# A change to a kernel

A Trainium2 kernel in Tile. Each change is traced through the code before it is run; then its result is given, and at the end why.

## The inputs

From the reference program:

~~~python
D_MODEL = 1024
BATCH = 1
SEQ = 256
DEPTH = 2
HEAD_DIM = 64
BRANCH_WIDTH = D_MODEL
N_BRANCH = 3
SSM_INNER = BRANCH_WIDTH
SSM_HEAD_DIM = 64
SSM_HEADS = SSM_INNER // SSM_HEAD_DIM
SSM_GROUPS = 4
SSM_HEADS_PER_GROUP = SSM_HEADS // SSM_GROUPS
SSM_STATE = 128
SSM_CONV_DIM = SSM_INNER + 2 * SSM_GROUPS * SSM_STATE
CONV_WIDTH = 4
SSD_CHUNK = 128
SWA_HEADS = BRANCH_WIDTH // HEAD_DIM
SWA_KV_HEADS = 4
SWA_GROUP = SWA_HEADS // SWA_KV_HEADS
SWA_WINDOW = 128
SWA_BLOCK = 128
FOX_HEADS = BRANCH_WIDTH // HEAD_DIM
FOX_BLOCK = 128
ROPE_THETA = 10000.0
NORM_EPS = 1e-6
IN_SIZES = (SSM_CONV_DIM, SSM_INNER, SSM_HEADS,
            SWA_HEADS * HEAD_DIM, SWA_KV_HEADS * HEAD_DIM, SWA_KV_HEADS * HEAD_DIM, BRANCH_WIDTH,
            FOX_HEADS * HEAD_DIM, FOX_HEADS * HEAD_DIM, FOX_HEADS * HEAD_DIM, FOX_HEADS, BRANCH_WIDTH,
            N_BRANCH * D_MODEL)
N_IN = sum(IN_SIZES)
DEPTH_2 = 1
MEM_LEN = 256
SSM_WIDTH = 512
SSM_GROUP = 16
SSM_STATE_2 = 64
def setup_inputs(seed=0):
    out = dict(first_inputs(seed))
    for name, value in second_inputs(seed + 1).items():
        if name != "x":
            out[name + "_2"] = value
    return out
def setup_inputs(seed=0):
    import zlib
    import numpy as np
    out = dict(_drawn_inputs(seed))
    spreads = {}
    factors = {'sinks': 3.731,
     'g_mem_2': 8.0,
     'lam_re_2': 64.0,
     'log_dt_2': 173.504,
     'c_im_2': 28.816,
     'g_q_2': 26.126,
     'g_k_2': 35.378,
     'g_qm_2': 6.594,
     'g_km_2': 7.961,
     'b_group_2': 52.976,
     'b_expert_2': 36.951,
     'lam_im_2': 8.0,
     'b_re_2': 8.0,
     'b_im_2': 8.0,
     'c_re_2': 8.0,
     'w_glu_2': 4.385,
     'g_ffn_2': 6.909}
    for name, (base, spread) in spreads.items():
        noise = np.random.default_rng([zlib.crc32(name.encode()), seed]).standard_normal(out[name].shape)
        drawn = base * np.exp(spread * noise) if base else spread * noise
        out[name] = __import__('jax').numpy.asarray(drawn.astype(out[name].dtype))
    for name, factor in factors.items():
        out[name] = (out[name] * factor).astype(out[name].dtype)
    return out
~~~

## The kernel

This version passes the check below. Parts that the changes do not touch are left out, as marked.

~~~python
import math
from contextlib import ExitStack, contextmanager
import numpy as np
import concourse.bass as bass
import concourse.tile as tile
from concourse import mybir
from concourse._compat import with_exitstack
import concourse._compat as _compat
def _warn_once_fixed(msg, *args, **kwargs):
    kwargs.pop("level", None)
_compat.warn_once_per_call_stack = _warn_once_fixed
_compat.log.warn_once_per_call_stack = _warn_once_fixed
# ... lines 13 to 25 left out
RAWX, RAWE = 4, 2
HP = 60
# ... lines 28 to 41 left out
def host_consts():
# ... lines 43 to 56 left out
    inv = np.float32(10000.0) ** (-np.arange(0, 64, 2, dtype=np.float32) / np.float32(64))
    ang = (pos[:, None] * inv[None, :]).astype(np.float32)
    c["rope"] = np.stack([np.cos(ang), np.sin(ang)]).astype(np.float32)
    inv2 = (1.0 / (np.float32(10000.0) ** (np.arange(0, 64, 2, dtype=np.float32) / np.float32(64)))).astype(np.float32)
    c["inv"] = inv2[None, :]
# ... lines 62 to 74 left out
    OFF2[_n] = _o
    _o += _s
# ... lines 77 to 93 stand in the diff
"""
TWO_PI = 6.283185
def bcast_rows(ap, n, p=128):
    return bass.AP(tensor=ap.tensor, offset=ap.offset, ap=[[0, p], [1, n]])
@with_exitstack
def tile_model(ctx: ExitStack, tc: tile.TileContext, I: dict, out: bass.AP):
    nc = tc.nc
    V, S, G, T = nc.vector, nc.scalar, nc.gpsimd, nc.tensor
    const = ctx.enter_context(tc.tile_pool(name="const", bufs=1))
# ... lines 103 to 109 stand in the diff
    lay = phase.enter_context(ExitStack())
    lc = lay.enter_context(tc.tile_pool(name="lc", bufs=1))
    common = {"th", "P", "PT", "cva", "cvt", "rstd", "rstd3", "ss", "nm", "es", "lsum"}
    def wtile(shape, dt, name, bufs=2):
        return (scope[0] if name in common else scope[-1]).tile(shape, dt, name=name, bufs=bufs)
    @contextmanager
    def scoped(name):
        with tc.tile_pool(name=name, bufs=2) as p:
            scope.append(p)
            yield
            scope.pop()
    def mm(o, l, r, start, stop):
        T.matmul(o, l, r, start=start, stop=stop)
    x = const.tile([128, 2, 1024], F32, name="x")
    ident = const.tile([128, 128], F32, name="ident")
    row0 = const.tile([128, 1024], F32, name="rowb", bufs=1)
    with tc.high_priority(100000):
        nc.sync.dma_start(x[:, 0], I["x"][0, 0:128, :])
        nc.sync.dma_start(row0, bcast_rows(I["norm_w"][0], 1024))
# ... lines 129 to 144 left out
        masks = wtile([128, 3, 128], F32, name="th")
# ... lines 146 to 157 left out
    halves = [(lambda: wp.tile([128, 2, 512], F32R, name="whi", bufs=WHI),
               lambda: wp.tile([128, 2, 512], F32R, name="wlo", bufs=WLO))]
    wcount, scount, share, knob = [0], [0], [SH1], [0]
# ... lines 161 to 173 left out
    def wsplit(raw, n):
        scount[0] += 1
        hi, lo = (f() for f in halves[scount[0] % len(halves)])
# ... lines 177 to 180 left out
    def packed(ps, raw, xT):
        hi, lo = (w.rearrange("p a (b n) -> p (a b) n", b=4) for w in wsplit(raw, 512))
# ... lines 183 to 187 left out
    def proj_tok(xT, src, c0, n, evict, KT=8):
        hv = wload(src, c0, n, KT)
        ps = [psum.tile([128, 512], F32, name="proj", bufs=3) for _ in range(2)]
        for i, (hi, lo) in enumerate(hv):
# ... lines 192 to 202 left out
    def proj_fm(xT, src, c0, n, evict, KT=8):
        for b0 in range(0, n // 128, 2):
            ps = [psum.tile([128, 512], F32, name="proj", bufs=3) for _ in range(2)]
            for k0 in range(0, KT, 4):
                hi, lo = (w.rearrange("p a (b n) -> p (a b) n", n=256)
                          for w in wpiece4(src, k0, c0 + b0 * 128))
                xh, xl = xT[k0 // 4]
                for b in range(2):
                    cs = slice(b * 128, b * 128 + 128)
# ... lines 212 to 223 left out
    def proj_plain(xf, src, c0, n, evict, KT=8):
        ps = [psum.tile([128, 512], F32, name="proj", bufs=3) for _ in range(2)]
        for k0 in range(0, KT, 2):
# ... lines 227 to 237 left out
    def unit(claim=False, dt=F32):
        u = act.tile([128, 1024], dt, name="u", bufs=16)
        if claim:
            G.memset(u[:, 0:1].bitcast(F32), 0.0)
        return u
# ... lines 243 to 245 left out
        hi, lo = half
        tt = slice(t * 128, t * 128 + 128)
        ps = psum.tile([128, 4, 128], F32, name="tp", bufs=2)
# ... lines 249 to 262 left out
        S.activation(dst, xt, AF.Square, accum_out=ss)
        r = rstd_of(ss, 1, 1024)
        V.scalar_tensor_tensor(dst, xt, r[:, 0:1], w_ap, op0=OP.mult, op1=OP.mult)
    def load_row(ap, n, name="rowb", bufs=1):
        w = (const.tile if name == "rowb" else wtile)([128, n], F32, name=name, bufs=bufs)
        nc.sync.dma_start(w, bcast_rows(ap, n))
        return w
# ... lines 270 to 280 left out
        th = wtile([128, 512], F32, name="th")
        S.activation(th, ps, AF.Tanh, scale=0.5)
        V.scalar_tensor_tensor(th, th, 1.0, ps, op0=OP.add, op1=OP.mult)
# ... lines 284 to 293 left out
        nh = len(heads)
        sc = psum.tile([128, 512], F32, name="sc", bufs=2)
# ... lines 296 to 306 left out
        P = wtile([128, 512], F32, name="P", bufs=2)
# ... lines 308 to 314 left out
        tp = psum.tile([128, 4, 128], F32, name="tp", bufs=2)
# ... lines 316 to 327 left out
    def layer(l):
# ... lines 329 to 359 left out
            a_ = wtile([128, 256], F32, name="cva")
            q_ = wtile([128, 256], F32, name="cva")
# ... lines 362 to 379 left out
            tp = psum.tile([128, 4, 128], F32, name="tp", bufs=2)
# ... lines 381 to 388 left out
            cw = wtile([128, 5, 16], F32, name="cw", bufs=1)
# ... lines 390 to 393 left out
            tp = psum.tile([128, 4, 128], F32, name="tp", bufs=2)
# ... lines 395 to 436 left out
                a = wtile([128, 256], F32, name="cva")
# ... lines 438 to 454 left out
                tp = psum.tile([128, 4, 128], F32, name="tp", bufs=2)
# ... lines 456 to 461 left out
        def a_ssd(c, t):
# ... lines 463 to 465 left out
                    ps = psum.tile([128, 512], F32, name="sc", bufs=2)
# ... lines 467 to 473 left out
            for h0 in range(8 * c, 8 * c + 8, nh):
                ps = psum.tile([128, 512], F32, name="sc", bufs=2)
                pw = ps.rearrange("p (h b l) -> p h b l", h=nh, b=t + 1)
                M = wtile([128, 512], F32, name="P", bufs=2)
# ... lines 478 to 487 left out
                E = G if knob[0] and (h0 // nh) % knob[0] == knob[0] - 1 else V
# ... lines 489 to 500 left out
            sq = wtile([128, 512], F32, name="th")
# ... lines 502 to 518 left out
        def rope(dst, src, t, nh):
# ... lines 520 to 522 left out
            u = wtile([128, 512], F32, name="th")
            uv = u[:, :nh * 32].rearrange("p (h d) -> p h d", h=nh)
            E = G if knob[0] else V
# ... lines 526 to 531 left out
        def b_rope(t):
# ... lines 533 to 540 left out
            qr = unit()
# ... lines 542 to 546 left out
                tp = psum.tile([128, 4, 128], F32, name="tp", bufs=2)
# ... lines 548 to 550 left out
            tp = psum.tile([128, 4, 128], F32, name="tp", bufs=2)
# ... lines 552 to 575 left out
        def z(i, c):
# ... lines 577 to 581 left out
            proj_tok(xT, W, OFF1["abc"[i] + "z"] + 512 * c, 512, lambda t, ps: mul_silu2(y[:, t], ps))
# ... lines 583 to 586 left out
        def gate(i, c):
            gb = load_row(I["gate_bias"][l, i, 512 * c:512 * c + 512], 512, name="gb", bufs=2)
# ... lines 589 to 592 left out
            proj_tok(xT, W, OFF1["gates"] + 1024 * i + 512 * c, 512, ev_g)
        def pr(i, c):
            if "m" not in Q:
                Q["m"] = merged_tiles()
            cs, gt, first = slice(512 * c, 512 * c + 512), gts[i, c], ("m", c) not in Q
            E = G if knob[0] else V
            Q["m", c] = True
            def ev_p(t, ps):
                m = Q["m"][t][:, cs]
                if first:
                    V.scalar_tensor_tensor(m, gt[:, t], 1.0, ps, op0=OP.add, op1=OP.mult)
                else:
                    V.scalar_tensor_tensor(gt[:, t], gt[:, t], 1.0, ps, op0=OP.add, op1=OP.mult)
# ... lines 606 to 612 stand in the diff
        for t in range(2):
            for c in range(2):
                tsplit(merged[t][:, 512 * c:512 * c + 512], t, pair[c], scale=0.5)
        return pair
    def layer_out(l, pair):
        for c in range(2):
            cs = slice(512 * c, 512 * c + 512)
# ... lines 620 to 632 stand in the diff
        V.tensor_scalar(nn, nn, -MAGIC, None, op0=OP.add)
        c1 = 6.28125
        c2 = float(np.float32(round((2 * math.pi - c1) * 2 ** 21) / 2 ** 21))
        c3 = 2 * math.pi - c1 - c2
# ... lines 637 to 658 stand in the diff
        V.tensor_scalar(ph, p, MAGIC, -MAGIC, op0=OP.add, op1=OP.add)
        V.tensor_sub(p, p, ph)
# ... lines 661 to 667 stand in the diff
        w = unit()
        n = w[:, 0:512]
        av, bv = arg[:, 0:512], w[:, 512:1024]
        full = [128, 2, 16, 16]
        tb = tsm[:, :, None, :].to_broadcast(full)
        def times(dst, src):
            V.tensor_tensor(dst.rearrange("p (k j t) -> p k j t", k=2, j=16), tb,
                            src[:, None, :, None].to_broadcast(full), op=OP.mult)
# ... lines 676 to 679 left out
        times(bv, pl)
        V.tensor_add(av, av, bv)
# ... lines 682 to 697 stand in the diff
        V.scalar_tensor_tensor(dst, t1, -0.693359375, dst, op0=OP.mult, op1=OP.add)
        V.scalar_tensor_tensor(dst, t1, 2.12194440e-4, dst, op0=OP.mult, op1=OP.add)
        V.tensor_scalar(t1, t1, -127.0, 127.0, op0=OP.max, op1=OP.min)
        V.tensor_scalar(t3, t1, 127.0, 8388608.0, op0=OP.add, op1=OP.mult)
        V.tensor_scalar(t2, dst, 1.0 / 5040, None, op0=OP.mult)
        for k in (720, 120, 24, 6, 2, 1):
# ... lines 704 to 718 stand in the diff
        V.reciprocal(dt, dt)
        V.tensor_mul(t1, n_re, lam[:, 0])
        V.tensor_mul(t2, n_im, lam[:, 1])
        V.tensor_add(t1, t1, t2)
        V.tensor_mul(f[:, 0], t1, dt)
        V.tensor_mul(t1, n_im, lam[:, 0])
        V.tensor_mul(t2, n_re, lam[:, 1])
# ... lines 726 to 754 stand in the diff
            bbf = self.bb.rearrange("p i c n -> p (i c n)")
            for a in range(2):
                ps_ = slice(64 * a, 64 * a + 64)
                for c, op in ((0, OP.subtract), (1, OP.add)):
                    base = bbf[ps_, 128 * c + 16 * a:128 * c + 16 * a + 16]
# ... lines 760 to 773 stand in the diff
            for c in range(2):
                T.transpose(tp[:, c, :], z[:, c].rearrange("p a d -> p (a d)"), ident)
# ... lines 776 to 787 stand in the diff
                               ap=[list(base.ap[0]), [stride, 2], [0, 16], [1, 16]])
            tu = unit()
            tw, tx = tu[:, 0:512], tu[:, 512:1024]
            v4 = lambda t: t.rearrange("p (c a b) -> p c a b", c=2, a=16)
            ca, sa = (cs[:, k + 256 + 16 * j:k + 272 + 16 * j][:, None, :, None].to_broadcast(full)
                      for k in (256, 848))
# ... lines 794 to 799 stand in the diff
            for c in range(2):
                mm(bu[:, 256 * c:256 * c + 256], self.bT[q][:, 2 * i + c, :], self.u[:, q, :], True, True)
            w, h = unit(), unit()
            A, B = w[:, 0:512], w[:, 512:1024]
            v2 = lambda t: t.rearrange("p (c s) -> p c s", c=2)
            hr, hi, m = h[:, 0:256], h[:, 256:512], h[:, 512:1024]
            V.tensor_tensor(v2(A), v2(bu), ct, op=OP.mult)
            V.tensor_tensor(v2(B), v2(bu), st, op=OP.mult)
            F.tensor_add(hr, A[:, 0:256], B[:, 256:512])
            F.tensor_sub(hi, A[:, 256:512], B[:, 0:256])
            rb = self.r[:, j:j + 1].to_broadcast([128, 256])
            V.tensor_tensor_scan(m[:, 0:256], rb, hr, 0.0, op0=OP.mult, op1=OP.add)
            V.tensor_tensor_scan(m[:, 256:512], rb, hi, 0.0, op0=OP.mult, op1=OP.add)
            V.tensor_tensor(v2(A), v2(m), ct, op=OP.mult)
            V.tensor_tensor(v2(B), v2(m), st, op=OP.mult)
            o = self.h[q][i // 2][:, 512 * (i % 2):512 * (i % 2) + 512]
            E.tensor_sub(o[:, 0:256], A[:, 0:256], B[:, 256:512])
            E.tensor_add(o[:, 256:512], B[:, 0:256], A[:, 256:512])
        def end(self, q):
# ... lines 819 to 826 stand in the diff
            V.tensor_mul(t, y, y)
            V.tensor_scalar(t, t, 0.044715, 1.0, op0=OP.mult, op1=OP.add)
# ... lines 829 to 831 left out
        def glu(self):
            out_ = unit().rearrange("p (q s) -> p q s", q=4)
            raw = [raw_piece(I["w_glu_2"][0], 0, 512, k0) for k0 in (0, 2)]
            for b0 in (0, 2):
                ps = [psum.tile([128, 512], F32, name="proj", bufs=3) for _ in range(2)]
                for b in range(2):
                    cs = slice(128 * (b0 + b), 128 * (b0 + b) + 128)
                    for K in range(4):
                        mm(ps[b][:, :256], raw[K // 2][:, K % 2, cs], self.u[:, K, :], K == 0, K == 3)
                for b in range(2):
                    th = wtile([128, 256], F32, name="cva")
                    S.activation(th, ps[b][:, :256], AF.Tanh, scale=0.25)
                    V.scalar_tensor_tensor(out_[:, b0 + b, :], th, 1.0, self.u[:, b0 + b, :], op0=OP.add, op1=OP.mult)
            return out_
    def rms_heads(src, nh, hd, grow, dst):
        sq = wtile([128, 512], F32, name="th")
# ... lines 848 to 857 left out
        else:
            S.activation(sq[:, :n], src, AF.Square)
            V.tensor_reduce(ss[:, :nh], sq[:, :n].rearrange("p (h d) -> p h d", h=nh), axis=AX.X, op=OP.add)
            rs = rstd_of(ss[:, :nh], nh, hd)
# ... lines 862 to 868 stand in the diff
        V.tensor_mul(dst[:, :, 0:32], x1, c)
        V.tensor_mul(uv, x2, s)
        V.tensor_sub(dst[:, :, 0:32], dst[:, :, 0:32], uv)
        V.tensor_mul(dst[:, :, 32:64], x2, c)
        V.tensor_mul(uv, x1, s)
        V.tensor_add(dst[:, :, 32:64], dst[:, :, 32:64], uv)
    def unit_row(ap):
        w = unit()
        nc.sync.dma_start(w, bcast_rows(ap, 1024))
# ... lines 878 to 890 left out
    def mem_kv(pair):
        kmT = unit().rearrange("p (j s) -> p j s", j=4)
        vm = unit().rearrange("p (t d) -> p t d", t=2)
        gk = load_row(I["g_km_2"][0], 128, name="gkm", bufs=1)
        def ev(t, ps):
            k = wtile([128, 512], F32, name="P")
            rms_heads(ps, 4, 128, gk, k)
            tp = psum.tile([128, 4, 128], F32, name="tp", bufs=2)
            for j in range(4):
                T.transpose(tp[:, j, :], k[:, j * 128:j * 128 + 128], ident)
            S.copy(kmT[:, :, t * 128:t * 128 + 128], tp)
        proj_tok(pair, I["w_mem_kv_2"][0], 0, 512, ev)
        proj_tok(pair, I["w_mem_kv_2"][0], 512, 512, lambda t, ps: S.copy(vm[:, t], ps))
        return kmT, vm
    def final_norm(wb):
        for t in range(2):
# ... lines 907 to 909 left out
            r = rstd_of(ss, 1, 1024)
# ... lines 911 to 917 stand in the diff
            if pair is not None:
                wf = load_row(I["final_norm_w"], 1024)
# ... lines 920 to 931 stand in the diff
                final_norm(wf)
        def normed():
            nonlocal xT, xf
            xf = [unit().rearrange("p (k s) -> p k s", k=4) for _ in range(2)]
            xT = normT(x, None, wm, xf)
        def memory_kv():
            nonlocal kmT, vm
            kmT, vm = mem_kv(mpair)
        def inputs():
            nonlocal u_fm
            u_fm = unit().rearrange("p (q s) -> p q s", q=4)
            proj_fm(xT, W, OFF2["u"], 512, lambda b, ps: S.copy(u_fm[:, b, :], ps))
            s5.start(u_fm)
        gq = load_row(I["g_q_2"][0], 64, name="gq", bufs=1)
        V.tensor_scalar(gq, gq, 0.125, None, op0=OP.mult)
        gk = load_row(I["g_k_2"][0], 64, name="gk", bufs=1)
        gqm = load_row(I["g_qm_2"][0], 128, name="gqm", bufs=1)
# ... lines 949 to 951 left out
        qr, qT, iT, kT, vk = [], None, None, None, ()
        vd = wtile([128, 2, 64], F32, name="vd", bufs=1)
        wi = wtile([128, 2, 4], F32, name="wi", bufs=1)
        def ev_kv(t, ps):
# ... lines 956 to 977 stand in the diff
            iT = unit().rearrange("p (j s) -> p j s", j=4)
            kT = unit().rearrange("p (j s) -> p j s", j=4)
            G.memset(kT, 0.0)
            proj_tok(xT, W, OFF2["k"], 452, ev_kv)
            for t in range(2):
                tt = slice(t * 128, t * 128 + 128)
                tp = psum.tile([128, 4, 128], F32, name="tp", bufs=2)
                for j in range(4):
                    T.transpose(tp[:, j, :], qr[t][:, 512 + j * 128:640 + j * 128], ident)
                S.copy(iT[:, 0:2, tt], tp[:, 0:2, :])
# ... lines 988 to 990 left out
        def queries():
            nonlocal qT
            qT = unit().rearrange("p (j s) -> p j s", j=4)
            proj_tok(xT, W, OFF2["q"], 512, ev_q)
            for t in range(2):
                tp = psum.tile([128, 4, 128], F32, name="tp", bufs=2)
                for j in range(4):
                    T.transpose(tp[:, j, :], qr[t][:, j * 128:j * 128 + 128], ident)
                S.copy(qT[:, :, t * 128:t * 128 + 128], tp)
        def positions():
            nonlocal vk
            sb = unit(True)
            pk = wtile([128, 256], mybir.dt.int32, name="cva")
            nc.sync.dma_start(pk, bcast_rows(I["positions_2"][0], 256))
            pq = wtile([128, 2], mybir.dt.int32, name="pos_i", bufs=1)
# ... lines 1006 to 1017 left out
            vk = kh, kl, valid, isc, qf
# ... lines 1019 to 1024 left out
                ps = psum.tile([128, 512], F32, name="sc", bufs=2)
# ... lines 1026 to 1028 left out
                rl = wtile([128, 512], F32, name="P")
# ... lines 1030 to 1063 left out
        def mem_q():
            R["qmT"] = qmT = unit().rearrange("p (j s) -> p j s", j=4)
            def ev_qm(t, ps):
                k = wtile([128, 512], F32, name="P")
                rms_heads(ps, 4, 128, gqm, k)
                tp = psum.tile([128, 4, 128], F32, name="tp", bufs=2)
# ... lines 1070 to 1087 left out
        def gate(i, c):
            R["gate", i, c] = gt = unit().rearrange("p (t d) -> p t d", t=2)
            (proj_plain if i == 0 else proj_tok)(xf if i == 0 else xT, W, OFF2["gates"] + 1024 * i + 512 * c, 512,
                                                 lambda t, ps: S.activation(gt[:, t], ps, AF.Tanh, scale=0.5))
        def up(i, c):
            name, w = (("ssm", "w_up_ssm_2"), ("dsa", "w_up_dsa_2"), ("mem", "w_up_mem_2"))[i]
            gt = R["gate", i, c]
# ... lines 1095 to 1098 left out
            def ev_p(t, ps):
# ... lines 1100 to 1105 left out
                else:
                    V.scalar_tensor_tensor(gt[:, t], gt[:, t], 1.0, ps, op0=OP.add, op1=OP.mult)
                    (G if i == 1 else V).tensor_add(merged[t][:, cs_], merged[t][:, cs_], gt[:, t])
            (proj_plain if i == 0 else proj_tok)([R[name]], I[w][0], 512 * c, 512, ev_p, KT=4)
        def glu():
            R["ssm"] = s5.glu()
        def ahead(n):
            for _ in range(n):
# ... lines 1114 to 1120 stand in the diff
        merged = R["merged"]
# ... lines 1122 to 1129 left out
    extra, turns, last, fetched, slots, firsts = [], [0], [], [], [], []
    flat = lambda w: w.rearrange("p a n -> p (a n)")
    kinds = dict(w=lambda: flat(wp.tile([128, 2, 512], F32, name="wraw", bufs=RAW)),
                 h=lambda: flat(wp.tile([128, 2, 512], F32, name="whi", bufs=WHI)),
                 l=lambda: flat(wp.tile([128, 2, 512], F32, name="wlo", bufs=WLO)),
# ... lines 1135 to 1141 stand in the diff
        turns[0] += 1
        if n < len(RING):
            w = kinds[RING[n]]()
            slots.append(w)
# ... lines 1146 to 1152 left out
    def fetch():
        nme, e, i = pieces[len(last)]
        with tc.high_priority(HPM):
# ... lines 1156 to 1175 left out
        V.tensor_reduce(mx, v, axis=AX.X, op=OP.max)
# ... lines 1177 to 1179 left out
        V.tensor_reduce(cm, oh, axis=AX.X, op=OP.max)
# ... lines 1181 to 1199 left out
    def moe(router):
# ... lines 1201 to 1205 left out
        V.tensor_scalar(ones, upper_f, 0.0, 1.0, op0=OP.mult, op1=OP.add)
# ... lines 1207 to 1220 left out
        R_ = lambda n, name: wtile([128, 2, n], F32, name=name, bufs=1)
        b_ = lambda v, n: v[:, :, None].to_broadcast([128, 2, n])
        with tc.high_priority(HPR):
            for c in range(2):
                for t in range(2):
                    cs = slice(512 * c, 512 * c + 512)
                    tsplit(x[:, t, cs], t, pair[c])
                    sq = wtile([128, 512], F32, name="th")
# ... lines 1229 to 1237 left out
            lgT = wtile([128, 512], F32, name="th")[:, 0:256]
# ... lines 1239 to 1242 left out
            tp = psum.tile([128, 4, 128], F32, name="tp", bufs=2)
            lg = wtile([128, 2, 36], F32, name="lg", bufs=1)
            for c in range(2):
                for t in range(2):
                    cs = slice(512 * c, 512 * c + 512)
# ... lines 1248 to 1256 left out
            mg, gate = (wtile([128, 2], F32, name=f"g{i}", bufs=1) for i in range(2))
# ... lines 1258 to 1308 left out
            tp = psum.tile([128, 4, 128], F32, name="tp", bufs=2).rearrange("p (k a) s -> p k (a s)", k=2)
# ... lines 1310 to 1318 left out
                tp = psum.tile([128, 4, 128], F32, name="tp", bufs=2)
# ... lines 1320 to 1348 left out
            hid = wtile([128, 512], F32, name="th")
# ... lines 1350 to 1353 left out
            tp = psum.tile([128, 4, 128], F32, name="tp", bufs=2)
# ... lines 1355 to 1361 left out
            po = [psum.tile([128, 512], F32, name="sc", bufs=2) for _ in range(2)]
# ... lines 1363 to 1372 left out
        def scatter(ys, c):
            cs = slice(512 * c, 512 * c + 512)
            for t in range(2):
                ps = psum.tile([128, 512], F32, name="pv", bufs=1) if t == 0 else \
                    psum.tile([128, 4, 128], F32, name="tp", bufs=2).rearrange("p a s -> p (a s)")
# ... lines 1378 to 1381 left out
        def store():
            for c in range(2):
                for t in range(2):
                    cs = slice(512 * c, 512 * c + 512)
                    nc.sync.dma_start(out[0, t * 128:(t + 1) * 128, cs], x[:, t, cs])
        xg, ohv = [], onehot(0)
        firsts.extend(unit(True) for _ in range(FIRST))
# ... lines 1389 to 1420 left out
        V.tensor_reduce(om, tm, axis=AX.X, op=OP.max)
        V.tensor_scalar(om, om, float(CAP), None, op0=OP.is_gt)
# ... lines 1423 to 1426 left out
        with tc.If(flag > 0):
# ... lines 1428 to 1433 left out
            turn, mine = wtile([128, 1], F32, name="turn", bufs=1), R_(32, "mine")
            V.memset(turn, 0.0)
            cw = wtile([128, 2], F32, name="cwo", bufs=1)
            xa = [unit().rearrange("p (k s) -> p k s", k=4) for _ in range(2)]
            for k in range(8):
                tp = psum.tile([128, 4, 128], F32, name="tp", bufs=2)
# ... lines 1440 to 1444 left out
            with tc.For_i(0, 32) as e:
# ... lines 1446 to 1450 left out
                for t in range(2):
                    ts = slice(128 * t, 128 * t + 128)
                    pg, pu = (psum.tile([128, 512], F32, name="proj", bufs=3) for _ in range(2))
                    for ps, nme in ((pg, "w_gate_2"), (pu, "w_up_2")):
                        for i in range(4):
# ... lines 1456 to 1458 left out
                            for j in range(2):
                                k = 2 * i + j
                                mm(ps, xa[k // 4][:, k % 4, ts], w[:, 512 * j:512 * j + 512], k == 0, k == 7)
                    hid = wtile([128, 512], F32, name="th")
                    S.activation(hid, pg, AF.Silu, scale=c3[:, t, 0, 2:3])
                    V.scalar_tensor_tensor(hid, hid, cw[:, t:t + 1], pu, op0=OP.mult, op1=OP.mult)
                    hT = wtile([128, 4, 128], F32, name="hT", bufs=1)
                    tp = psum.tile([128, 4, 128], F32, name="tp", bufs=2)
# ... lines 1467 to 1469 left out
                    S.copy(hT, tp)
                    po = [psum.tile([128, 512], F32, name="sc", bufs=2) for _ in range(2)]
                    for k in range(4):
                        w = ring()
                        nc.sync.dma_start(w, at("w_down_2").rearrange("(p k) n -> p k n", k=4)[:, k])
                        for c in range(2):
                            mm(po[c], hT[:, k], w[:, 512 * c:512 * c + 512], k == 0, k == 3)
                    for c in range(2):
                        cs = slice(512 * c, 512 * c + 512)
                        V.tensor_add(x[:, t, cs], x[:, t, cs], po[c])
            store()
    def run_moe(router):
        phase.close()
# ... lines 1483 to 1492 stand in the diff
    run_moe(router)
_INS = ["x", "norm_w", "w_in", "conv_w", "conv_b", "dt_bias", "a_log", "d_skip", "ssm_norm_w", "sinks", "f_bias",
        "gate_bias", "w_proj", "w_out", "final_norm_w", "mem_2", "positions_2", "g_mix_2", "g_mem_2", "w_in_2",
        "lam_re_2", "lam_im_2", "log_dt_2", "b_re_2", "b_im_2", "c_re_2", "c_im_2", "d_skip_2", "w_glu_2", "g_q_2",
# ... lines 1497 to 1515 left out
~~~

## The check

Each version is built for the chip and then run in the instruction-level simulator with its race detector on. The run must end, and the outputs must be finite and agree with the reference within bounds. A version can fail by a data race, a semaphore race, a deadlock, NaN or inf, wrong values, a read of memory that it has not written, or a refusal by the build. The simulator fills memory that was never written with NaN and refuses most reads of bytes that still belong to an earlier tile. Tile gives a tile its slot at its first write; tiles of one tag take their slots in the order in which the code first writes them, while other ready work may be reordered; a deadlock over slots is found when the kernel is built.

## Change 1, to the kernel above

~~~diff
--- before.py
+++ after.py
@@ -77,17 +77,18 @@
 MAGIC = 12582912.0
 OWN = ("b", "as_", "br", "p")
 ORDER1 = ["""
-dt cq,1 cw cv,1 ax,0/6 cv,0 cq,0/3 ck,0 bk ck,1/6 ca,0,0 ca,1,0 ad,0 ax,1 ax,2 ca,1,1 g,2,1/6 ax,3/3 as_,0,0/0
-z,2,1/0 ca,0,1 g,2,0/3 ad,1 bq,0/0 as_,0,1/3 z,2,0/0 p,2,0/1 bq,1/0 as_,1,0/2 as_,1,1/2 br,0/1 p,2,1/0 z,0,1/6
-br,1/1 ba,1,0 ba,0,0 ba,0,1 g,0,1 g,1,0/3 z,0,0/6 g,1,1 z,1,0/2 ba,1,1 g,0,0/2 p,0,0/0 z,1,1/4 p,0,1 p,1,0/0
-p,1,1/1
+dt cq,1 cw cv,1 ax,0/6 cv,0 cq,0/3 ck,0 sa bk ck,1/6 ca,0,0 ca,1,0 sp ad,0 ax,1 ax,2 ca,1,1 turn,0 g,2,1/6 ax,3/3
+as_,0,0/0 z,2,1/0 turn,1 ca,0,1 g,2,0/3 ad,1 bq,0/0 turn,2 as_,0,1/3 z,2,0/0 p,2,0/1 bq,1/0 turn,3 as_,1,0/2
+as_,1,1/2 br,0/1 p,2,1/0 turn,4 z,0,1/6 br,1/1 ba,1,0 ba,0,0 turn,5 ba,0,1 g,0,1 g,1,0/3 z,0,0/6 turn,6 g,1,1
+z,1,0/2 ba,1,1 g,0,0/2 turn,7 p,0,0/0 z,1,1/4 p,0,1 p,1,0/0 p,1,1/1
 """, """
-cw cv,1 dt cq,1/6 ck,0 cq,0 ck,1 cv,0/2 bq,0/3 g,2,0 ax,1/2 g,2,1/6 ca,0,0 ca,1,0 bq,1 ca,0,1 ax,2/0 ax,0 z,2,0
-ax,3 ad,0 ca,1,1 ad,1 as_,0,0/1 as_,0,1/3 z,2,1 as_,1,0 g,1,0/3 bk/3 br,0 br,1/1 as_,1,1 z,0,0 ba,0,0 p,2,1/0
-z,0,1/6 ba,0,1 p,2,0/1 ba,1,0 g,0,1/3 ba,1,1 z,1,1/4 z,1,0/2 g,1,1 g,0,0 p,0,1/0 p,0,0 p,1,0/1 p,1,1/1
+cw cv,1 dt cq,1/6 ck,0 cq,0 cl ck,1 cv,0/2 bq,0/3 mat,0 g,2,0 ax,1/2 g,2,1/6 mat,1 ca,0,0 ca,1,0 bq,1 ca,0,1 mat,2
+ax,2/0 ax,0 z,2,0 mat,3 ax,3 ad,0 ca,1,1 turn,8 ad,1 as_,0,0/1 as_,0,1/3 turn,9 z,2,1 as_,1,0 g,1,0/3 turn,10 bk/3
+br,0 br,1/1 turn,11 as_,1,1 z,0,0 ba,0,0 turn,12 p,2,1/0 z,0,1/6 ba,0,1 p,2,0/1 turn,13 ba,1,0 g,0,1/3 ba,1,1
+turn,14 z,1,1/4 z,1,0/2 g,1,1 turn,15 g,0,0 p,0,1/0 p,0,0 p,1,0/1 p,1,1/1
 """]
 ORDER2 = """
-ahead,2 mn sa sp lo wm nt kv prep,0 u/6 b,0,1/1 keys/6 vk mem_q sel,0 queries/3 mem,0 b,0,0/3 gate,2,1/6 mem,1 b,0,3/1
+ahead,2 mn sp lo wm nt kv prep,0 u/6 b,0,1/1 keys/6 vk mem_q sel,0 queries/3 mem,0 b,0,0/3 gate,2,1/6 mem,1 b,0,3/1
 gate,2,0/0 prep,1 up,2,0 up,2,1/0 b,1,0 sel,1 b,0,2/0 b,1,1/1 end,0 dsa,0 dsa,1 gate,1,1/0 b,1,2/2 b,1,3/1
 prep,2 gate,1,0 up,1,0/6 up,1,1/3 b,2,0 end,1 prep,3 b,2,2/2 b,3,0 b,3,2 b,2,1/1 b,2,3/1 gate,0,1 gate,0,0
 b,3,1/1 end,2 b,3,3/0 end,3 glu/2 up,0,1/2 up,0,0/2 ahead,6
@@ -103,7 +104,10 @@
     wp = ctx.enter_context(tc.tile_pool(name="wp", bufs=2))
     psum = ctx.enter_context(tc.tile_pool(name="psum", bufs=1, space=PS))
     act = ctx.enter_context(tc.tile_pool(name="act", bufs=1))
-    early = ctx.enter_context(tc.tile_pool(name="early", bufs=1, side="right"))
+    dram = ctx.enter_context(tc.tile_pool(name="dram", bufs=1, space=bass.MemoryType.DRAM))
+    made = ExitStack()
+    sp = made.enter_context(tc.tile_pool(name="s5", bufs=1, side="right"))
+    early = []
     phase = ctx.enter_context(ExitStack())
     wk = phase.enter_context(tc.tile_pool(name="wk", bufs=2))
     scope = [wk]
@@ -606,7 +610,7 @@
                     E.tensor_add(m, m, gt[:, t])
             proj_tok(zp[i], I["w_proj"][l, i], 512 * c, 512, ev_p)
         steps = dict(dt=a_steps, cw=a_conv, ck=c_k, cq=c_q, cv=c_v, ca=c_att, ax=a_x, ad=a_dt, as_=a_ssd, bq=b_q, bk=b_kv, br=b_rope, ba=b_att,
-                     z=z, g=gate, p=pr)
+                     z=z, g=gate, p=pr, sa=made_.sines, sp=made_.states, cl=made_.clear, mat=made_.mat, turn=made_.turn)
         run_steps(ORDER1[l], steps, SH1)
         merged = Q["m"]
         pair = [half_pair(), half_pair()]
@@ -620,13 +624,15 @@
             proj_tok(pair, I["w_out"][l], 512 * c, 512,
                      lambda t, ps: V.tensor_add(x[:, t, cs], x[:, t, cs], ps))
     def sin_args():
-        arg = unit()[:, 0:592]
-        pi_ = wtile([128, 2], mybir.dt.int32, name="pos_i", bufs=1)
+        au = unit()
+        arg, nn, rows, inv = au[:, 0:592], au[:, 592:656], au[:, 656:784], au[:, 784:816]
+        phi = au[:, 816:864].rearrange("p (a j) -> p a j", a=3)
+        pf = au[:, 864:866]
+        pi_ = sp.tile([128, 2], mybir.dt.int32, name="pos_i", bufs=1)
         nc.sync.dma_start(pi_, I["positions_2"][0].rearrange("(t p) -> p t", p=128))
-        pf = wtile([128, 2], F32, name="pos_f", bufs=1)
         V.tensor_copy(pf, pi_)
-        inv = load_row(I["c_inv"][0], 32, name="inv", bufs=1)
-        ang, nn = arg[:, 512:576], wtile([128, 64], F32, name="angn", bufs=1)
+        nc.sync.dma_start(inv, bcast_rows(I["c_inv"][0], 32))
+        ang = arg[:, 512:576]
         V.tensor_tensor(ang.rearrange("p (t d) -> p t d", t=2), inv[:, None, :].to_broadcast([128, 2, 32]),
                         pf[:, :, None].to_broadcast([128, 2, 32]), op=OP.mult)
         V.tensor_scalar(nn, ang, 1.0 / (2 * math.pi), MAGIC, op0=OP.mult, op1=OP.add)
@@ -637,22 +643,20 @@
         for c in (c1, c2, c3):
             V.scalar_tensor_tensor(ang, nn, -c, ang, op0=OP.mult, op1=OP.add)
         V.tensor_scalar(ang, ang, 3.1415925, -3.1415925, op0=OP.min, op1=OP.max)
-        rows = wtile([128, 128], F32, name="s5rows", bufs=1)
         V.memset(rows, 0.0)
         nc.sync.dma_start(rows[0:16, :], I["lam_re_2"][0].rearrange("(j a) p -> j (a p)", a=2))
         nc.sync.dma_start(rows[32:48, :], I["lam_im_2"][0].rearrange("(j a) p -> j (a p)", a=2))
-        ld = wtile([128, 2], F32, name="s5ld", bufs=1)
+        ld = sp.tile([128, 2], F32, name="s5ld", bufs=1)
         nc.sync.dma_start(ld[64:80, :], I["log_dt_2"][0].rearrange("(j a) -> j a", a=2))
         V.tensor_copy(rows[64:80, :].rearrange("p (a n) -> p a n", a=2), ld[64:80, :, None].to_broadcast([16, 2, 64]))
         tp = psum.tile([128, 4, 128], F32, name="tp", bufs=2)
         T.transpose(tp[:, 0, :], rows, ident)
-        lam = wtile([128, 2, 16], F32, name="s5lam", bufs=1)
+        lam = sp.tile([128, 2, 16], F32, name="s5lam", bufs=1)
         V.tensor_copy(lam[:, 0], tp[:, 0, 0:16])
         V.tensor_copy(lam[:, 1], tp[:, 0, 32:48])
-        dt = wtile([128, 16], F32, name="s5dt", bufs=1)
+        dt = sp.tile([128, 16], F32, name="s5dt", bufs=1)
         V.tensor_copy(dt, tp[:, 0, 64:80])
         exp_acc(dt, dt)
-        phi = wtile([128, 3, 16], F32, name="s5phi", bufs=1)
         p, ph, pl = phi[:, 0], phi[:, 1], phi[:, 2]
         V.tensor_mul(p, lam[:, 1], dt)
         V.tensor_scalar(p, p, 1.0 / (2 * math.pi), None, op0=OP.mult)
@@ -661,7 +665,7 @@
         V.tensor_scalar(ph, p, MAGIC / 65536, -MAGIC / 65536, op0=OP.add, op1=OP.add)
         V.tensor_sub(pl, p, ph)
         V.tensor_scalar(arg[:, 576:592], p, TWO_PI, None, op0=OP.mult)
-        tsm = wtile([128, 2, 16], F32, name="tsm", bufs=1)
+        tsm = sp.tile([128, 2, 16], F32, name="tsm", bufs=1)
         for k, step in enumerate((1, 16)):
             G.iota(tsm[:, k], pattern=[[step, 16]], base=0, channel_multiplier=0,
                    allow_small_or_imprecise_dtypes=True)
@@ -682,16 +686,16 @@
         V.tensor_scalar(n, av, MAGIC, -MAGIC, op0=OP.add, op1=OP.add)
         V.tensor_sub(av, av, n)
         V.tensor_scalar(av, av, TWO_PI, None, op0=OP.mult)
-        cs = wtile([128, 1440], F32, name="cs", bufs=1)
+        cs = sp.tile([128, 1440], F32, name="cs", bufs=1)
         S.activation(cs[:, 848:1440], arg, AF.Sin)
         S.activation(cs[:, 0:256], arg[:, 0:256], AF.Sin, scale=-1.0)
         S.activation(arg, arg, AF.Abs)
         S.activation(cs[:, 256:848], arg, AF.Sin, scale=-1.0, bias=half_pi)
         return cs, lam, dt
     def exp_acc(dst, src, shape_tag="ea"):
-        t1 = wtile([128, 16], F32, name=shape_tag + "1", bufs=1)
-        t2 = wtile([128, 16], F32, name=shape_tag + "2", bufs=1)
-        t3 = wtile([128, 16], mybir.dt.int32, name=shape_tag + "3", bufs=1)
+        t1 = sp.tile([128, 16], F32, name=shape_tag + "1", bufs=1)
+        t2 = sp.tile([128, 16], F32, name=shape_tag + "2", bufs=1)
+        t3 = sp.tile([128, 16], mybir.dt.int32, name=shape_tag + "3", bufs=1)
         V.tensor_scalar(dst, src, -200.0, 200.0, op0=OP.max, op1=OP.min)
         V.tensor_scalar(t1, dst, 1.0 / math.log(2.0), MAGIC, op0=OP.mult, op1=OP.add)
         V.tensor_scalar(t1, t1, -MAGIC, None, op0=OP.add)
@@ -704,15 +708,15 @@
             V.scalar_tensor_tensor(t2, t2, 1.0 / k, dst, op0=OP.add, op1=OP.mult)
         V.scalar_tensor_tensor(dst, t2, 1.0, t3.bitcast(F32), op0=OP.add, op1=OP.mult)
     def s5_params(cs, lam, dt):
-        r = wtile([128, 16], F32, name="s5r", bufs=1)
+        r = sp.tile([128, 16], F32, name="s5r", bufs=1)
         V.tensor_mul(r, lam[:, 0], dt)
         exp_acc(r, r)
-        nt = wtile([128, 4, 16], F32, name="s5cs", bufs=1)
+        nt = sp.tile([128, 4, 16], F32, name="s5cs", bufs=1)
         n_re, n_im, t1, t2 = (nt[:, i] for i in range(4))
         V.tensor_mul(n_re, cs[:, 832:848], r)
         V.tensor_scalar(n_re, n_re, -1.0, None, op0=OP.add)
         V.tensor_mul(n_im, cs[:, 1424:1440], r)
-        f = wtile([128, 2, 16], F32, name="s5f", bufs=1)
+        f = sp.tile([128, 2, 16], F32, name="s5f", bufs=1)
         V.tensor_mul(t1, lam[:, 0], lam[:, 0])
         V.tensor_mul(t2, lam[:, 1], lam[:, 1])
         V.tensor_add(dt, t1, t2)
@@ -726,29 +730,37 @@
         V.tensor_sub(t1, t1, t2)
         V.tensor_mul(f[:, 1], t1, dt)
         return r, f
-    class S5:
-        def __init__(self, cs, r, f):
-            self.cs, self.r, self.f = cs, r, f
-            self.bT, self.h = {}, {}
-            self.pm = wtile([128, 2, 2], F32, name="s5pm", bufs=1)
+    class Made:
+        def __init__(self):
+            self.rot = [dram.tile([128, 1024], F32, name=f"rot{n}") for n in range(8)]
+            self.mats = [dram.tile([128, 2, 1024], F32, name=f"mats{n}") for n in range(4)]
+            self.misc = dram.tile([128, 144], F32, name="misc")
+        def sines(self):
+            self.par = sin_args()
+        def states(self):
+            cs = self.cs = self.par[0]
+            r, self.f = s5_params(*self.par)
+            nc.sync.dma_start(self.misc[:, 0:64], cs[:, 768:832])
+            nc.sync.dma_start(self.misc[:, 64:128], cs[:, 1360:1424])
+            nc.sync.dma_start(self.misc[:, 128:144], r)
+            self.pm = sp.tile([128, 2, 2], F32, name="s5pm", bufs=1)
             nc.sync.dma_start(self.pm.rearrange("p a b -> p (a b)"), I["c_cmask"])
-            self.dsk = wtile([128, 4], F32, name="s5d", bufs=1)
-            nc.sync.dma_start(self.dsk, I["d_skip_2"][0].rearrange("(q p) -> p q", p=128))
+        def clear(self):
             self.bb = unit().rearrange("p (i c n) -> p i c n", i=4, c=2)
             G.memset(self.bb, 0.0)
             self.cz = unit().rearrange("p (c i n) -> p c i n", c=2, i=4)
             G.memset(self.cz, 0.0)
-        def start(self, u_fm):
-            self.u = u_fm
-        def prep(self, q):
-            bs = wtile([128, 2, 4, 16], F32, name="s5b")
-            cr = wtile([128, 2, 64], F32, name="s5c")
+        def mat(self, q):
+            u = unit()
+            bs = u[:, 0:128].rearrange("p (c i h) -> p c i h", c=2, i=4)
+            cr = u[:, 128:256].rearrange("p (c d) -> p c d", c=2)
+            tb = u[:, 256:512].rearrange("p (c n) -> p c n", c=4)
+            z = u[:, 512:768].rearrange("p (c a d) -> p c a d", c=2, a=2)
             for c, (b_, c_) in enumerate((("b_re_2", "c_re_2"), ("b_im_2", "c_im_2"))):
                 nc.sync.dma_start(bs[:, c], I[b_][0].rearrange("(j a) p h -> (a p) j h", a=2)[:, 4 * q:4 * q + 4])
                 nc.sync.dma_start(cr[:, c], I[c_][0].rearrange("g h p -> (g h) p")[128 * q:128 * q + 128, :])
             fr = self.f[:, 0, 4 * q:4 * q + 4, None].to_broadcast([128, 4, 16])
             fi = self.f[:, 1, 4 * q:4 * q + 4, None].to_broadcast([128, 4, 16])
-            tb = wtile([128, 4, 64], F32, name="s5t", bufs=1)
             tbv = tb.rearrange("p c (i h) -> p c i h", i=4)
             for k, (c, ff) in enumerate(((0, fr), (1, fi), (1, fr), (0, fi))):
                 V.tensor_tensor(tbv[:, k], bs[:, c], ff, op=OP.mult)
@@ -760,14 +772,14 @@
                     dst = bass.AP(tensor=base.tensor, offset=base.offset,
                                   ap=[list(base.ap[0]), [288, 4], [1, 16]])
                     V.tensor_tensor(dst, tbv[ps_, 2 * c], tbv[ps_, 2 * c + 1], op=op)
-            bT = self.bT[q] = unit().rearrange("p (k n) -> p k n", k=8)
+            bT = unit()
             bb8 = self.bb.rearrange("p i c n -> p (i c) n")
             for k0 in (0, 4):
                 tp = psum.tile([128, 4, 128], F32, name="tp", bufs=2)
                 for k in range(4):
                     T.transpose(tp[:, k, :], bb8[:, k0 + k, :], ident)
-                S.copy(bT[:, k0:k0 + 4, :], tp)
-            z = wtile([128, 2, 2, 64], F32, name="s5z", bufs=1)
+                S.copy(bT[:, 128 * k0:128 * k0 + 512].rearrange("p (k n) -> p k n", k=4), tp)
+            nc.sync.dma_start(self.mats[q][:, 0], bT)
             V.tensor_tensor(z, cr[:, :, None, :].to_broadcast([128, 2, 2, 64]),
                             self.pm[:, :, :, None].to_broadcast([128, 2, 2, 64]), op=OP.mult)
             tp = psum.tile([128, 4, 128], F32, name="tp", bufs=2)
@@ -776,12 +788,10 @@
             czf = self.cz.rearrange("p c i n -> p (c i n)")
             dst = bass.AP(tensor=czf.tensor, offset=czf.offset, ap=[list(czf.ap[0]), [512, 2], [160, 4], [1, 32]])
             S.copy(dst, tp[:, 0:2, :].rearrange("p c (i n) -> p c i n", i=4))
-            self.h[q] = [unit() for _ in range(2)]
-        def block(self, q, i):
-            j = 4 * q + i
-            E, F = (G if knob[0] & m else V for m in (1, 2))
+            nc.sync.dma_start(self.mats[q][:, 1], czf)
+        def turn(self, j):
+            cs = self.cs
             full = [128, 2, 16, 16]
-            cs = self.cs
             def pairs(k0, stride):
                 base = cs[:, k0 + 16 * j:k0 + 16 * j + 16]
                 return bass.AP(tensor=base.tensor, offset=base.offset,
@@ -794,6 +804,33 @@
             G.tensor_tensor(v4(tw), pairs(256, 592), ca, op=OP.mult)
             G.tensor_tensor(v4(tx), pairs(0, 256), sa, op=OP.mult)
             G.tensor_tensor(tw, tw, tx, op=OP.add)
+            nc.sync.dma_start(self.rot[j // 2][:, 512 * (j % 2):512 * (j % 2) + 512], tw)
+    class S5:
+        def __init__(self):
+            self.bT, self.cz, self.rot, self.h = {}, {}, {}, {}
+            self.rr = wtile([128, 144], F32, name="s5m", bufs=1)
+            nc.sync.dma_start(self.rr, made_.misc)
+            self.rope, self.r = self.rr[:, 0:128], self.rr[:, 128:144]
+            self.dsk = wtile([128, 4], F32, name="s5d", bufs=1)
+            nc.sync.dma_start(self.dsk, I["d_skip_2"][0].rearrange("(q p) -> p q", p=128))
+        def start(self, u_fm):
+            self.u = u_fm
+        def prep(self, q):
+            with tc.high_priority(HP):
+                b, c = unit(), unit()
+                nc.sync.dma_start(b, made_.mats[q][:, 0])
+                nc.sync.dma_start(c, made_.mats[q][:, 1])
+            self.bT[q] = b.rearrange("p (k n) -> p k n", k=8)
+            self.cz[q] = c.rearrange("p (c i n) -> p c i n", c=2, i=4)
+            self.h[q] = [unit() for _ in range(2)]
+        def block(self, q, i):
+            j = 4 * q + i
+            E, F = (G if knob[0] & m else V for m in (1, 2))
+            if j // 2 not in self.rot:
+                with tc.high_priority(HP):
+                    self.rot[j // 2] = unit()
+                    nc.sync.dma_start(self.rot[j // 2], made_.rot[j // 2])
+            tw = self.rot[j // 2][:, 512 * (j % 2):512 * (j % 2) + 512]
             two = [128, 2, 256]
             ct, st = tw[:, None, 0:256].to_broadcast(two), tw[:, None, 256:512].to_broadcast(two)
             bu = psum.tile([128, 512], F32, name="sc", bufs=2)
@@ -819,8 +856,8 @@
             ps = psum.tile([128, 512], F32, name="pv", bufs=1)
             for i in range(4):
                 o = self.h[q][i // 2][:, 512 * (i % 2):512 * (i % 2) + 512]
-                mm(ps[:, 0:256], self.cz[:, 0, i, :], o[:, 0:256], i == 0, False)
-                mm(ps[:, 0:256], self.cz[:, 1, i, :], o[:, 256:512], False, i == 3)
+                mm(ps[:, 0:256], self.cz[q][:, 0, i, :], o[:, 0:256], i == 0, False)
+                mm(ps[:, 0:256], self.cz[q][:, 1, i, :], o[:, 256:512], False, i == 3)
             y = self.u[:, q, :]
             V.scalar_tensor_tensor(y, y, self.dsk[:, q:q + 1], ps[:, 0:256], op0=OP.mult, op1=OP.add)
             t = wtile([128, 256], F32, name="cva")
@@ -862,7 +899,7 @@
             V.tensor_tensor(dv, sv, rs[:, :nh, None].to_broadcast([128, nh, hd]), op=OP.mult)
         V.tensor_tensor(dv, dv, grow[:, None, :].to_broadcast([128, nh, hd]), op=OP.mult)
     def rope2(dst, src, cs, t, nh):
-        c, s = (cs[:, k + 512 + 32 * t:k + 544 + 32 * t][:, None, :].to_broadcast([128, nh, 32]) for k in (256, 848))
+        c, s = (cs[:, k + 32 * t:k + 32 * t + 32][:, None, :].to_broadcast([128, nh, 32]) for k in (0, 64))
         x1, x2 = src[:, :, 0:32], src[:, :, 32:64]
         u = wtile([128, 512], F32, name="th")
         uv = u[:, :nh * 32].rearrange("p (h d) -> p h d", h=nh)
@@ -911,7 +948,7 @@
             V.scalar_tensor_tensor(x[:, t], x[:, t], r[:, 0:1], wb, op0=OP.mult, op1=OP.mult)
     def block2(pair=None):
         W = I["w_in_2"][0]
-        mpair = xT = xf = kmT = vm = u_fm = s5 = wm = wf = par = None
+        mpair = xT = xf = kmT = vm = u_fm = s5 = wm = wf = None
         def memory_norm():
             nonlocal mpair, wf
             mpair = mem_norm()
@@ -920,12 +957,9 @@
         def norm_weights():
             nonlocal wm
             wm = unit_row(I["g_mix_2"][0])
-        def sines():
-            nonlocal par
-            par = sin_args()
         def states():
             nonlocal s5
-            s5 = S5(par[0], *s5_params(*par))
+            s5 = S5()
         def finish_layer():
             if pair is not None:
                 layer_out(1, pair)
@@ -956,22 +990,22 @@
             kn = wtile([128, 64], F32, name="kn")
             rms_heads(ps[:, 0:64], 1, 64, gk, kn)
             kk = qr[t][:, 768:896].rearrange("p (a d) -> p a d", a=2)
-            rope2(kk[:, 0:1], kn[:, None, :], par[0], t, 1)
+            rope2(kk[:, 0:1], kn[:, None, :], s5.rope, t, 1)
             V.tensor_copy(kk[:, 1], kk[:, 0])
             S.copy(vd[:, t], ps[:, 64:128])
             qn = wtile([128, 256], F32, name="cva")
             S.mul(qn, ps[:, 128:384], 0.125)
-            rope2(qr[t][:, 512:768].rearrange("p (h d) -> p h d", h=4), qn.rearrange("p (h d) -> p h d", h=4), par[0], t, 4)
+            rope2(qr[t][:, 512:768].rearrange("p (h d) -> p h d", h=4), qn.rearrange("p (h d) -> p h d", h=4), s5.rope, t, 4)
             kin = wtile([128, 64], F32, name="kn")
             S.copy(kin, ps[:, 384:448])
             kk = qr[t][:, 896:1024].rearrange("p (a d) -> p a d", a=2)
-            rope2(kk[:, 0:1], kin[:, None, :], par[0], t, 1)
+            rope2(kk[:, 0:1], kin[:, None, :], s5.rope, t, 1)
             V.tensor_copy(kk[:, 1], kk[:, 0])
             S.mul(wi[:, t], ps[:, 448:452], 0.5)
         def ev_q(t, ps):
             qn = wtile([128, 512], F32, name="P")
             rms_heads(ps, 8, 64, gq, qn)
-            rope2(qr[t][:, 0:512].rearrange("p (h d) -> p h d", h=8), qn.rearrange("p (h d) -> p h d", h=8), par[0], t, 8)
+            rope2(qr[t][:, 0:512].rearrange("p (h d) -> p h d", h=8), qn.rearrange("p (h d) -> p h d", h=8), s5.rope, t, 8)
         def keys():
             nonlocal iT, kT
             qr.extend(unit() for _ in range(2))
@@ -1114,7 +1148,7 @@
                 fetch()
         steps = dict(keys=keys, queries=queries, mem_q=mem_q, mem=memory, sel=select, dsa=dsa, gate=gate, up=up, glu=glu,
                      vk=positions, ahead=ahead,
-                     mn=memory_norm, wm=norm_weights, sa=sines, sp=states, lo=finish_layer, nt=normed, kv=memory_kv,
+                     mn=memory_norm, wm=norm_weights, sp=states, lo=finish_layer, nt=normed, kv=memory_kv,
                      u=inputs, **{n: lambda *a, n=n: getattr(s5, n)(*a) for n in ("prep", "block", "end")})
         steps["b"] = steps.pop("block")
         run_steps(ORDER2, steps, SH2)
@@ -1135,7 +1169,7 @@
                  T=lambda: flat(act.tile([128, 4, 256], F32, name="Thi", bufs=4)),
                  t=lambda: flat(act.tile([128, 4, 256], F32, name="Tlo", bufs=4)),
                  x=lambda: extra[0].tile([128, 1024], F32, name="wx", bufs=RAWX),
-                 e=lambda: early.tile([128, 1024], F32, name="we", bufs=RAWE),
+                 e=lambda: early[0].tile([128, 1024], F32, name="we", bufs=RAWE),
                  b=lambda: const.tile([128, 1024], F32, name="rowb", bufs=1), u=unit)
     def ring():
         n = turns[0]
@@ -1483,10 +1517,13 @@
         scope[:] = [ctx.enter_context(tc.tile_pool(name="moe", bufs=2))]
         extra.append(ctx.enter_context(tc.tile_pool(name="wx", bufs=1)))
         moe(router)
+    made_ = Made()
     with scoped("b1"):
         layer_out(0, layer(0))
         pair = layer(1)
     lay.close()
+    made.close()
+    early.append(ctx.enter_context(tc.tile_pool(name="early", bufs=1, side="right")))
     with scoped("b2"):
         block2(pair)
         router = router_weights()
~~~

### Trace

1. The diff, hunk by hunk.
 - `ORDER1` gains `sa`, `sp`, `cl`, `mat,0..3` and `turn,0..15`; `ORDER2` loses `sa`.
 - Pools: a DRAM pool `dram`, and `sp` on the right side in `made`; `early` becomes a list.
 - `steps` of the layer gets the `made_` methods.
 - `sin_args`: `nn`, `rows`, `inv`, `phi`, `pf` become slices of one unit `au`; small tiles and `cs` move to `sp`.
 - `exp_acc` and `s5_params` move to `sp`.
 - `Made` holds DRAM tiles `rot0..7`, `mats0..3`, `misc`; `mat(q)` and `turn(j)` store to them.
 - `S5`: `prep` loads two units (`bT`, `cz`) per q; `block` loads one unit `rot[j // 2]` per pair of blocks.
 - `end` reads `self.cz[q]`; `rope2` uses offsets 0 and 64; `par` goes away.
 - `early[0]` in `ring`; `made.close()` and `early` opened before `b2`.

2. Right-side space. `sp` per partition, padded to 32 bytes: `pos_i` 32, `s5ld` 32, `s5lam` 128, `s5dt` 64, three `ea` tiles 192, `tsm` 128, `cs` 5760, `s5r` 64, `s5cs` 256, `s5f` 128, `s5pm` 32, in all 6816. `early` held 2 x 4096 = 8192 over the same time, so the right side shrinks during the layers. It returns to 8192 after `made.close()`.

3. Slices of `au`. `arg` 0:592, `nn` 592:656, `rows` 656:784, `inv` 784:816, `phi` 816:864, `pf` 864:866. None overlap. `rows` is cleared by `V.memset(rows, 0.0)` before its DMAs and the transpose. `inv` and `pf` are written before the product. This closes.

4. Do the columns of `misc` match their readers? The angles sit at `arg[:, 512:576]`. The cosine goes to `cs[:, 256:848]`, thus 768:832; the sine to 848:1440, thus 1360:1424. These are stored at 0:64 and 64:128, and `r` at 128:144. `rope2` reads k = 0 and 64 with 32 columns per t, and `self.r` is 128:144. The values match.

5. Are all DRAM bytes written before their reads? `turn,0..7` fill both halves of `rot0..3` and `turn,8..15` those of `rot4..7`. `mat,0..3` write both planes of `mats`. `bT` goes to columns 0:512 for k0 = 0 and 512:1024 for k0 = 4. In `mat`, `bs` 0:128, `cr` 128:256, `tb` 256:512 and `z` 512:768 are disjoint and written before use. The DRAM tiles come from a pool, so the accesses are tracked. `cz` keeps its zero background, and the DMA out precedes the next q's `S.copy` as a tracked read.

6. `early[0]` is read only when `ring()` draws an `e`; the printed `fetch` calls come from `ahead` in `ORDER2`, after the append. `cs` in `turn` lives in `sp`, closed only after `layer(1)`.

7. Units in `block2`. `u = act.tile([128, 1024], dt, name="u", bufs=16)` has 16 slots. The old `block` took one transient unit for the rotation; the new one keeps `self.rot[j // 2]` until both blocks of the pair have run. The old `cz` was one unit; the new one is a unit per q. Question: can the order in `ORDER2` hold more than 16?

8. First trips. `b,0,1` (j=1) loads rot 0 and `b,0,0` ends it. `b,0,3` loads rot 1, `b,1,0` rot 2, `b,0,2` ends rot 1, `b,1,1` ends rot 2. At most two rotations are live, which by itself settles nothing for the later stretch.

9. The late stretch is `b,2,0 end,1 prep,3 b,2,2/2 b,3,0 b,3,2 b,2,1/1 b,2,3/1 gate,0,1 gate,0,0 b,3,1/1 end,2 b,3,3/0`.
 - `b,2,0` (j=8): rot 4, next used by `b,2,1`.
 - `b,2,2` (j=10): rot 5, next used by `b,2,3`.
 - `b,3,0` (j=12): rot 6, next used by `b,3,1`.
 - `b,3,2` (j=14): rot 7, next used by `b,3,3`.
 No pair is complete when `b,2,1` starts, so four rotation units are live.

10. Other units at the start of `b,2,1`:
 - `bT[2]`, `cz[2]`, `bT[3]`, `cz[3]`: 4, needed by `b,2,1`, `b,3,1` and the two ends.
 - `h[2][0]`, `h[2][1]`, `h[3][0]`, `h[3][1]`: 4, first written by `b,2,0`, `b,2,2`, `b,3,0`, `b,3,2`, read by `end,2` and `end,3`.
 - `u_fm`: 1, read by the later ends and `glu`.
 - `xf`: 2, read by `gate,0,1` and `gate,0,0` through `proj_plain(... xf ...)`.
 With the rotations, 4 + 4 + 4 + 1 + 2 = 15. `merged` and any held gate could only add; its lines are left out and are not counted.

11. The state is reachable by this minimum count: at `b,3,2`, 14 are held before `h[3][1]`, `w` and `h` make 16, `h` is finished once `A` and `B` are formed from `m`, and `h[3][1]` takes that slot. After `w` retires, 15 remain.

12. `b,2,1` then runs `w, h = unit(), unit()`. `V.tensor_tensor(v2(A), v2(bu), ct, ...)` is the first write of `w`, the 16th slot. `F.tensor_add(hr, ...)` is the first write of `h` and needs a 17th. `w` cannot retire, because `A` and `B` are read by that add and afterwards rewritten.

13. Can any holder leave first? Rot 4 is in use by this block. Rot 5, 6 and 7 wait for later blocks. The q=2 and q=3 matrices and `h` tiles wait for later blocks or ends. `xf` waits for gates 0, whose own output units come later in the tag's first-write order than this `h`. `high_priority(HP)` does not add a slot or move that order. So nothing can release.

14. Does the same count contradict the passing code? There `b,2,1` had one `cz`, two `bT`, four `h`, `u_fm` and two `xf`, 10 in all, with `tu`, `w`, `h` 13. Even two `merged` units give 15, which fits. The change adds four pending rotations and one `cz`, less the one transient rotation, a net of four.

15. Weighing: arithmetic, column offsets, space and DRAM writes close. The slot cycle in `b,2,1` needs at least 17 of 16 units on every schedule. The forecast is a deadlock over the `u` slots, found when the kernel is built.

Verdict before the run: it deadlocks (chance of passing: 6 in 100).

### Result

The version deadlocked.

~~~text
DeadlockException: Deadlock detected!
Tile rowb_9206 (needed by I-9207, InstDMACopy from kernel.py::272) is waiting for a slot of tag 'rowb' (without tag= or offset=, a tile's tag is its name) of pool 'const' (bufs=1); all of that tag's slots are held by rowb_7598.
Tile gb_8618 (needed by I-8619, InstDMACopy from kernel.py::272) is waiting for a slot of tag 'gb' (without tag= or offset=, a tile's tag is its name) of pool 'b1' (bufs=2); all of that tag's slots are held by gb_7287, gb_8232.
Tile u_5960 (needed by I-5966, InstTensorCopy from kernel.py::781) is waiting for a slot of tag 'u' (without tag= or offset=, a tile's tag is its name) of pool 'act' (bufs=16); all of that tag's slots are held by u_4746, u_4906, u_5035, u_5036, u_5171, u_5300, u_5302, u_5304, u_5305, u_5440, u_5517, u_5518, u_5630, u_5709, u_5868, u_5947.
Tile tp_5975 (needed by I-5976, InstMatmult from kernel.py::787) is waiting for a slot of tag 'tp' (without tag= or offset=, a tile's tag is its name) of pool 'psum' (bufs=2); all of that tag's slots are held by tp_5961, tp_5967.
Tile P_6058 (needed by I-6059, InstActivation from kernel.py::313) is waiting for a slot of tag 'P' (without tag= or offset=, a tile's tag is its name) of pool 'wk' (bufs=2); all of that tag's slots are held by P_5996, P_6024.
Tile sc_6182 (needed by I-6183, InstMatmult from kernel.py::126) is waiting for a slot of tag 'sc' (without tag= or offset=, a tile's tag is its name) of pool 'psum' (bufs=2); all of that tag's slots are held by sc_6046, sc_6074.
Tile cva_6446 (needed by I-6447, InstActivation from kernel.py::442) is waiting for a slot of tag 'cva' (without tag= or offset=, a tile's tag is its name) of pool 'wk' (bufs=2); all of that tag's slots are held by cva_6368, cva_6376.
[cut]
~~~

## Trying a fix

The decisive entry is u_5960, wanted by I-5966 at line 781, the first S.copy into bT in mat. Counting from u_5947, four DMAs and eight `V.tensor_tensor` give 5960, so u_5947 is mat's own u. P and sc tiles follow soon after, so this is likely mat,1, just before ca,0,0. The message is cut. cl holds bb and cz from before ck,1 through mat,3; u and bT make four units, but the layer leaves three. ORDER1[1] needs its cl and mat steps first, while few units are held. Each turn takes one unit and needs no other tile, so turns can stay. Trace steps 9 to 12 predict another shortage in block2: four half-used rotations stay held. There each block should load its half into h, and m can reuse A.

~~~diff
--- before.py
+++ after.py
@@ -83,6 +83,7 @@
 z,1,0/2 ba,1,1 g,0,0/2 turn,7 p,0,0/0 z,1,1/4 p,0,1 p,1,0/0 p,1,1/1
 """, """
-cw cv,1 dt cq,1/6 ck,0 cq,0 cl ck,1 cv,0/2 bq,0/3 mat,0 g,2,0 ax,1/2 g,2,1/6 mat,1 ca,0,0 ca,1,0 bq,1 ca,0,1 mat,2
-ax,2/0 ax,0 z,2,0 mat,3 ax,3 ad,0 ca,1,1 turn,8 ad,1 as_,0,0/1 as_,0,1/3 turn,9 z,2,1 as_,1,0 g,1,0/3 turn,10 bk/3
+cl mat,0 mat,1 mat,2 mat,3
+cw cv,1 dt cq,1/6 ck,0 cq,0 ck,1 cv,0/2 bq,0/3 g,2,0 ax,1/2 g,2,1/6 ca,0,0 ca,1,0 bq,1 ca,0,1
+ax,2/0 ax,0 z,2,0 ax,3 ad,0 ca,1,1 turn,8 ad,1 as_,0,0/1 as_,0,1/3 turn,9 z,2,1 as_,1,0 g,1,0/3 turn,10 bk/3
 br,0 br,1/1 turn,11 as_,1,1 z,0,0 ba,0,0 turn,12 p,2,1/0 z,0,1/6 ba,0,1 p,2,0/1 turn,13 ba,1,0 g,0,1/3 ba,1,1
 turn,14 z,1,1/4 z,1,0/2 g,1,1 turn,15 g,0,0 p,0,1/0 p,0,0 p,1,0/1 p,1,1/1
@@ -827,9 +828,8 @@
             j = 4 * q + i
             E, F = (G if knob[0] & m else V for m in (1, 2))
-            if j // 2 not in self.rot:
-                with tc.high_priority(HP):
-                    self.rot[j // 2] = unit()
-                    nc.sync.dma_start(self.rot[j // 2], made_.rot[j // 2])
-            tw = self.rot[j // 2][:, 512 * (j % 2):512 * (j % 2) + 512]
+            w, h = unit(), unit()
+            tw = h[:, 512:1024]
+            with tc.high_priority(HP):
+                nc.sync.dma_start(tw, made_.rot[j // 2][:, 512 * (j % 2):512 * (j % 2) + 512])
             two = [128, 2, 256]
             ct, st = tw[:, None, 0:256].to_broadcast(two), tw[:, None, 256:512].to_broadcast(two)
@@ -837,8 +837,7 @@
             for c in range(2):
                 mm(bu[:, 256 * c:256 * c + 256], self.bT[q][:, 2 * i + c, :], self.u[:, q, :], True, True)
-            w, h = unit(), unit()
             A, B = w[:, 0:512], w[:, 512:1024]
             v2 = lambda t: t.rearrange("p (c s) -> p c s", c=2)
-            hr, hi, m = h[:, 0:256], h[:, 256:512], h[:, 512:1024]
+            hr, hi, m = h[:, 0:256], h[:, 256:512], w[:, 0:512]
             V.tensor_tensor(v2(A), v2(bu), ct, op=OP.mult)
             V.tensor_tensor(v2(B), v2(bu), st, op=OP.mult)
@@ -848,4 +847,5 @@
             V.tensor_tensor_scan(m[:, 0:256], rb, hr, 0.0, op0=OP.mult, op1=OP.add)
             V.tensor_tensor_scan(m[:, 256:512], rb, hi, 0.0, op0=OP.mult, op1=OP.add)
+            A, B = B, h[:, 0:512]
             V.tensor_tensor(v2(A), v2(m), ct, op=OP.mult)
             V.tensor_tensor(v2(B), v2(m), st, op=OP.mult)
~~~

At the head of layer 1 the matrices need four units, with their inputs ready since layer 0. In block2 a block takes two units where the original took three, which pays for the extra cz after prep,3; earlier, the absent bb and shared cz offset the per-q cz. m overwrites A only after hr and hi have read it. The risks are units held by left-out prelude code, a late count close to 16, and a hidden space or value fault. Chance of passing: 70 in 100.

The patched version passed the check.

The pass confirms the two edits together, the one to `ORDER1[1]` and the one to `block`; neither was run alone, so block2's shortage remains a prediction. It was not run on a chip. The patch cures the reported fault by moving the matrix work to a place where the layer holds fewer units of `u`; the edit to `block` lowers the demand in block 2. It gives up the spread of matrix work through layer 1 and the load shared by two blocks. "`ORDER1[1]` needs its cl and mat steps first" is too strong: layer 0, after `sp`, could be another place. Few units held at the head was a guess at left-out lines.

## Why change 1 failed

The deciding rule is the kernel's `bufs=16` on tag `u`, with slots given at first writes in code order. A unit whose last uses in a step wait for the step's next unit (here through the two `tp` slots, held by tp_5961 and tp_5967) cannot make room for that next unit, and a layer's later units cannot pass it in that order. Before the change this work stood in block 2's `prep`, outside the layer, so the layer's own units never met it.

On a chip. The build stops while the instructions are being ordered, so no program exists and nothing reaches a chip.

The trace in hindsight. The verdict was right, but by another place: steps 12 to 15 put the stop in `b,2,1`, while the message reports a `mat` in layer 1. Step 15's "The slot cycle in `b,2,1`" is therefore not the cycle reported. Step 5 checked `mat` for data only, and no step counted its units inside a layer.

The block 2 count, a minimum without `merged`, itself recounts: 4 rotations + 4 matrices + 4 `h` + `u_fm` + 2 `xf` = 15, `w` 16, `h` 17. It is a likely second fault, which no run showed by itself; the patched version removes it by ending each rotation with its block. Steps 2 (6816 bytes) and 14 (13 units) hold too. The lines that steps 3 to 5 argued for are kept in the patched version, and its pass agrees with them.

To carry over. When work that takes units of a shared tag moves into another phase, count that tag's live tiles at the new place, including tiles kept between calls, as well as in the phase it left.
